# A change to a kernel

A Trainium2 kernel in raw Bass. Each change is traced through the code before it is run; then its result is given, and at the end why.

## The inputs

From the reference program:

~~~python
D_MODEL = 1024
BATCH = 1
SEQ = 256
DEPTH = 2
N_A_LAYERS = DEPTH // 2
N_B_LAYERS = DEPTH - N_A_LAYERS
N_DENSE = (DEPTH + 1) // 2
N_MOE = DEPTH // 2
DN_HEADS = 8
DN_DK = 128
DN_DV = 128
DN_CONV = 4
DN_CHUNK = 64
SW_Q_HEADS = 16
SW_KV_HEADS = 4
SW_HEAD_DIM = 64
SW_WINDOW = 128
SW_BLOCK = 128
D_FF = 2816
N_EXPERTS = 8
TOP_K = 2
D_EXPERT = 2816
DEEP_ALPHA = (2 * DEPTH) ** 0.25
DEEP_BETA = (8 * DEPTH) ** -0.25
LN_EPS = 1e-5
RMS_EPS = 1e-6
kernel_name = "yoco_deltanet_swa_sink_alibi_moe_deepnorm"
_drawn_inputs = setup_inputs
def setup_inputs(seed: int = 0) -> dict:
    key = jax.random.key(seed)
    ks = jax.random.split(key, 20)
    f32 = jnp.float32
    D = D_MODEL
    def nrm(k, shape, scale):
        return jax.random.normal(k, shape, f32) * scale
    dn_in_width = 2 * DN_HEADS * DN_DK + 2 * DN_HEADS * DN_DV + 2 * DN_HEADS
    dt = jnp.exp(jax.random.uniform(ks[3], (N_A_LAYERS, DN_HEADS), f32,
                                    math_log(1e-3), math_log(1e-1)))
    dt_bias = dt + jnp.log(-jnp.expm1(-dt))
    n_kv = SW_KV_HEADS * SW_HEAD_DIM
    w_k = nrm(ks[7], (D, n_kv), D ** -0.5)
    w_v = nrm(ks[8], (D, n_kv), D ** -0.5 * DEEP_BETA)
    return {
        "x": jax.random.normal(ks[0], (BATCH, SEQ, D), f32),
        "dn_w_in": nrm(ks[1], (N_A_LAYERS, D, dn_in_width), D ** -0.5),
        "dn_conv_w": nrm(ks[2], (N_A_LAYERS, DN_CONV, 2 * DN_HEADS * DN_DK + DN_HEADS * DN_DV), DN_CONV ** -0.5),
        "dn_a_log": jnp.log(jax.random.uniform(ks[4], (N_A_LAYERS, DN_HEADS), f32, 1.0, 16.0)),
        "dn_dt_bias": dt_bias,
        "dn_norm_w": 1.0 + nrm(ks[5], (N_A_LAYERS, DN_DV), 0.02),
        "dn_w_out": nrm(ks[6], (N_A_LAYERS, DN_HEADS * DN_DV, D), (DN_HEADS * DN_DV) ** -0.5 * DEEP_BETA),
        "w_kv_shared": jnp.concatenate([w_k, w_v], axis=1),
        "sw_w_q": nrm(ks[9], (N_B_LAYERS, D, SW_Q_HEADS * SW_HEAD_DIM), D ** -0.5),
        "sw_sinks": nrm(ks[10], (N_B_LAYERS, SW_Q_HEADS), 1.0),
        "sw_w_out": nrm(ks[11], (N_B_LAYERS, SW_Q_HEADS * SW_HEAD_DIM, D), (SW_Q_HEADS * SW_HEAD_DIM) ** -0.5 * DEEP_BETA),
        "ffn_w_gu": nrm(ks[12], (N_DENSE, D, 2 * D_FF), D ** -0.5),
        "ffn_w_down": nrm(ks[13], (N_DENSE, D_FF, D), D_FF ** -0.5 * DEEP_BETA),
        "moe_w_router": nrm(ks[14], (N_MOE, D, N_EXPERTS), D ** -0.5),
        "moe_w_gu": nrm(ks[15], (N_MOE, N_EXPERTS, D, 2 * D_EXPERT), D ** -0.5),
        "moe_w_down": nrm(ks[16], (N_MOE, N_EXPERTS, D_EXPERT, D), D_EXPERT ** -0.5 * DEEP_BETA),
        "ln_g": 1.0 + nrm(ks[17], (DEPTH, 2, D), 0.02),
        "ln_b": nrm(ks[18], (DEPTH, 2, D), 0.02),
    }
def setup_inputs(seed=0):
    import zlib
    import numpy as np
    out = dict(_drawn_inputs(seed))
    spreads = {}
    factors = {'dn_norm_w': 8.0, 'sw_sinks': 4.658}
    for name, (base, spread) in spreads.items():
        noise = np.random.default_rng([zlib.crc32(name.encode()), seed]).standard_normal(out[name].shape)
        drawn = base * np.exp(spread * noise) if base else spread * noise
        out[name] = __import__('jax').numpy.asarray(drawn.astype(out[name].dtype))
    for name, factor in factors.items():
        out[name] = (out[name] * factor).astype(out[name].dtype)
    return out
~~~

## The kernel

This version passes the check below. Parts that the changes do not touch are left out, as marked.

~~~python
from contextlib import ExitStack
import concourse.bass as bass
from concourse import mybir
ALU = mybir.AluOpType
ACT = mybir.ActivationFunctionType
AX = mybir.AxisListType
F32 = mybir.dt.float32
F32R = mybir.dt.float32r
U32 = mybir.dt.uint32
I32 = mybir.dt.int32
P = 128
BIG = 1.0e30
# ... lines 13 to 16 left out
def trunk(nc, x_in, w_in, conv_w, a_log, dt_bias, norm_w, w_out, w_kv, w_q, sinks, w_o, w_gu, w_down,
          w_router, moe_gu, moe_down, ln_g, ln_b, out):
    _, T, D = x_in.shape
    NB = T // P
    KD = D // P
# ... lines 22 to 29 left out
    FF = w_down.shape[1]
    FC = FF // 256
    E = w_router.shape[2]
# ... lines 33 to 41 left out
    U_O = U_Q + 4
    U_MOE = U_O + 4
    CHUNKS = FF // 512 + 1
    GU_E = 4 * (CHUNKS - 1) + 2
    PER_E = GU_E + FC
# ... lines 47 to 52 left out
    with ctx:
        def sb(name, shape, dt=F32, where=None):
            return (where or ctx).enter_context(nc.sbuf_tensor(name, shape, dt))
        def sem(name):
            return ctx.enter_context(nc.semaphore(name))
# ... lines 58 to 63 left out
        ident = sb("ident", [P, P])
# ... lines 65 to 68 left out
        lnsum = sb("lnsum", [P, NB])
# ... lines 70 to 73 left out
        ps = ctx.enter_context(nc.psum_tensor("ps", [P, 8, 512], F32))
# ... lines 75 to 108 left out
        xT_hi = sb("xT_hi", [P, KD, T], F32R)
        xT_lo = sb("xT_lo", [P, KD, T], F32R)
# ... lines 111 to 130 left out
        xg = sb("xg", [P, D])
        xg_hi = sb("xg_hi", [P, KD, P], F32R)
        xg_lo = sb("xg_lo", [P, KD, P], F32R)
        sgE = sb("sgE", [P, 2, 512])
        actE = sb("actE", [P, 2, 512])
        hE_hi = sb("hE_hi", [P, 2 * FC, P], F32R)
# ... lines 137 to 149 stand in the diff
        tied = sb("tied", [P, NB * E, E])
        lgs = sb("lgs", [P, NB, E])
        rank = sb("rank", [P, NB, E])
        pick = sb("pick", [P, 2, NB, E])
        top = sb("top", [P, 2, NB, E])
        m12 = sb("m12", [P, 2, NB, 1])
# ... lines 156 to 162 stand in the diff
        hi_ready, lo_ready, unit_used = sem("hi_ready"), sem("lo_ready"), sem("unit_used")
        x_here, small_here, bcast_here = sem("x_here"), sem("small_here"), sem("bcast_here")
        ln_here, sink_here = sem("ln_here"), sem("sink_here")
        consts = sem("consts")
        turned, turn_hi, turn_lo = sem("turned"), sem("turn_hi"), sem("turn_lo")
        ln_mean, ln_square, ln_var, ln_rstd, ln_done = sem("ln_mean"), sem("ln_square"), sem("ln_var"), sem("ln_rstd"), [sem(f"ln_done{b}") for b in range(NB)]
        conv_step, tap_ready, silu_done = sem("conv_step"), sem("tap_ready"), sem("silu_done")
        z_done, cw_turned, cw_here = sem("z_done"), sem("cw_turned"), sem("cw_here")
        ab_cut, ab_mm, ab_here = sem("ab_cut"), sem("ab_mm"), sem("ab_here")
        g_act, g_dve, g_pe = sem("g_act"), sem("g_dve"), sem("g_pe")
        block0_done, x_scaled = sem("block0_done"), sem("x_scaled")
        q_turned, q_squared, k_squared, ss_here, rk_here = (
            sem(n) for n in ("q_turned", "q_squared", "k_squared", "ss_here", "rk_here"))
        kv_turned, kv_taken = sem("kv_turned"), sem("kv_taken")
        gdiff, gmin, decay_here, dmul = sem("gdiff"), sem("gmin"), sem("decay_here"), sem("dmul")
        kback, kback_taken = sem("kback"), sem("kback_taken")
        kk_mm, kk_taken, kq_taken, kq_decayed = (sem(n) for n in ("kk_mm", "kk_taken", "kq_taken", "kq_decayed"))
        kscaled, qg_here = sem("kscaled"), sem("qg_here")
        inv_id, inv_p, inv_pc, inv_r, inv_rc = (sem(f"inv_{n}") for n in ("id", "p", "pc", "r", "rc"))
        scan_mm, scan_ev = sem("scan_mm"), sem("scan_ev")
        o_mm, o_sq, o_ms, o_rms, o_done = (sem(f"o_{n}") for n in ("mm", "sq", "ms", "rms", "done"))
        zn_done = sem("zn_done")
        ffn_silu, ffn_act, ffn_hi, ffn_lo = sem("ffn_silu"), sem("ffn_act"), sem("ffn_hi"), sem("ffn_lo")
        kB_act, kB_dve, vB_here, qB_here = sem("kB_act"), sem("kB_dve"), sem("vB_here"), sem("qB_here")
        sc_mm, sc_max, sc_exp, sc_prob = sem("sc_mm"), sem("sc_max"), sem("sc_exp"), sem("sc_prob")
        pt_mm, pt_taken, pv_mm, pv_hi, pv_lo = (sem(f"{n}") for n in ("pt_mm", "pt_taken", "pv_mm", "pv_hi", "pv_lo"))
        sc_bias = sem("sc_bias")
        wab_here, wr_here = sem("wab_here"), sem("wr_here")
        xT_act, xT_dve, lg_mm, sel_here, w2_here = (sem(n) for n in ("xT_act", "xT_dve", "lg_mm", "sel_here", "w2_here"))
        w2_arg, pos_mm, route_here = (sem(n) for n in ("w2_arg", "pos_mm", "route_here"))
        oneh_here, row_here, xe_clear, dispatched = (sem(n) for n in ("oneh_here", "row_here", "xe_clear", "dispatched"))
# ... lines 194 to 199 stand in the diff
        dve_chain, act_chain, pool_chain = sem("dve_chain"), sem("act_chain"), sem("pool_chain")
        def columns(w, n0, n1, width):
            return w[:, n0:n1].rearrange("(k p) (c n) -> c p k n", p=P, n=width)
        qkv_v = columns(w_in[0], 0, QKV * P, 256)
        z_v = w_in[0][:, QKV * P:QKV * P + D].rearrange("(a k p) (c n) -> a c p k n", p=P, k=4, n=512)
        out_v = w_out[0].rearrange("(u k p) n -> u p k n", p=P, k=2)
        gu_v = columns(w_gu[0], 0, 2 * FF, 256)
        down_v = w_down[0].rearrange("(u k p) n -> u p k n", p=P, k=2)
        kv_v = columns(w_kv, 0, 2 * HKV * HD, 256)
        q_v = columns(w_q[0], 0, D, 256)
# ... lines 210 to 218 stand in the diff
            return buf[:, j % (RAW if buf is raw else CUT), :]
        def xT_part(buf, s):
            return buf[:, 4 * (s % 2):4 * (s % 2) + 4, (s // 2) * P:(s // 2) * P + P]
        @block.sync
        def _(sp_):
# ... lines 224 to 265 left out
            def experts(p):
                base = U_MOE + p * E * PER_E
# ... lines 268 to 285 left out
        def _(pool):
            n = [0]
            def link(ins):
                n[0] += 1
                ins.then_inc(pool_chain, 1)
            def settle():
                pool.wait_ge(pool_chain, n[0])
            def select(t, op, fill, base, pattern, mult):
                settle()
                link(pool.affine_select(out=t, in_=t, compare_op=op, fill=fill, base=base,
                                        pattern=pattern, channel_multiplier=mult))
# ... lines 297 to 299 left out
            pool.sem_inc(consts, 1)
# ... lines 301 to 327 left out
            pool.sem_inc(consts, 1)
# ... lines 329 to 344 left out
            for c, s in ((0, egl), (1, eg)):
                pool.tensor_tensor(kt[:, c, :, :], kt[:, c, :, :],
                                   s[:, :].unsqueeze(2).to_broadcast([P, H, P]), ALU.mult).then_inc(kscaled, 1)
# ... lines 348 to 356 left out
            for b in range(NB):
                v = zn[:, b, :].rearrange("p (h d) -> p h d", h=H)
                pool.tensor_tensor(v, v, nw[:, :].unsqueeze(1).to_broadcast([P, H, P]), ALU.mult).then_inc(zn_done, 1)
# ... lines 360 to 371 left out
            link(pool.memset(before[:, :, :], 1.0))
            select(before[:, :, :], ALU.is_gt, 0.0, 0, [[1, E], [-1, E]], 0)
            link(pool.iota(iota[:, :], [[1, P]], base=1, channel_multiplier=0, allow_small_or_imprecise_dtypes=True))
            link(pool.memset(xTf[:, 0:4, :], 0.0))
            settle()
# ... lines 377 to 383 stand in the diff
            norm(1)
            link(pool.memset(kT2[64:128, :, 0, :], 0.0))
            link(pool.memset(kT2[0:64, :, 1, :], 0.0))
            settle()
            pool.dma_start(sk[:, :], sinks[0].partition_broadcast(P)).then_inc(sink_here, 16)
            for c, (base, op) in enumerate(((0, ALU.is_ge), (P, ALU.is_gt), (0, ALU.is_ge))):
                d = dist[:, c * P:(c + 1) * P]
                link(pool.iota(d, [[-1, P]], base=base, channel_multiplier=1, allow_small_or_imprecise_dtypes=True))
                if c == 1:
                    select(d, ALU.is_gt, BIG, 0, [[1, P]], -1)
# ... lines 394 to 396 left out
            pool.sem_inc(consts, 1)
# ... lines 398 to 400 left out
            for b in range(NB):
                for i in range(2):
                    pool.indirect_dma_start(xe, bass.IndirectOffsetOnAxis(ap=row[:, i, b, :], axis=0), x[:, b, :], None
                                            ).then_inc(dispatched, 16)
            pool.wait_ge(dispatched, 32 * NB)
            def gathers(p):
                for e in range(E):
                    s = E * p + e
                    if s:
# ... lines 410 to 432 stand in the diff
        def scan_moves():
            vn = vb[:, 0, :, :], vb[:, 1, :, :]
            Wt = Dm[:, 0:H, :]
# ... lines 436 to 439 left out
        def _(act):
            def cut_hi(j, it=0):
                act.wait_ge(raw_in[j % RAW], 32 * (j // RAW + 1) + 32 * (PER_IT // RAW) * it)
                if j >= CUT:
                    act.wait_ge(unit_used, j - CUT + 1 + PER_IT * it)
                act.activation(slot(hi, j), slot(raw, j), ACT.Copy).then_inc(hi_ready, 1)
            def used(j, it=0):
                act.wait_ge(unit_used, j + 1 + PER_IT * it)
            def copy(dst, src, scale=1.0):
                return act.activation(dst, src, ACT.Copy, scale=scale)
            def turn(i):
                for s in range(4):
                    act.wait_ge(turned, 4 * i + s + 1)
                    copy(xT_part(xT_hi, s), ps[:, 4 + s, :].rearrange("p (k t) -> p k t", k=4)).then_inc(turn_hi, 1)
            def deviation(i, b, bank):
                act.wait_ge(ln_mean, 2 * i + b + 1)
                act.activation(ps[:, bank + 2 * b:bank + 2 * b + 2, :].rearrange("p b n -> p (b n)"), x[:, b, :], ACT.Square,
                               scale=1.0 / 32, bias=lnmu32[:, b:b + 1], accum_out=lnvr[:, b:b + 1]).then_inc(ln_square, 1)
                act.wait_ge(ln_square, 2 * i + b + 1)
                act.activation(lnve[:, b:b + 1], lnvr[:, b:b + 1], ACT.Copy, bias=1e-5).then_inc(ln_var, 1)
            act.dma_start(wab[:, :, :], w_in[0][:, QKV * P + D:].rearrange("(k p) n -> p k n", p=P)).then_inc(wab_here, 16)
            act.dma_start(cw_rows[:, :], conv_w[0].rearrange("a (c p) -> (a c) p", p=P)).then_inc(small_here, 16)
            act.wait_ge(wab_here, 16)
            copy(wab_hi[:, :, :], wab[:, :, :]).then_inc(ab_cut, 1)
# ... lines 464 to 466 left out
            copy(cw[:, :], ps[:, 0, 0:TAPS * QKV]).then_inc(cw_here, 1)
# ... lines 468 to 479 left out
            def squares(which, ready_, done, junk):
                for gr in range(4):
                    b, h0 = gr // 2, 4 * (gr % 2)
                    act.wait_ge(ready_, gr + 1)
                    for i in range(4):
                        last = act.activation(junk(gr, i), ps[:, 4 + gr, i * P:(i + 1) * P], ACT.Square,
                                              accum_out=ss[:, which, h0 + i, b:b + 1])
# ... lines 487 to 531 left out
            def take_kq(gr):
                act.wait_ge(kk_mm, gr + 1)
                copy(DT[:, 4 * gr:4 * gr + 4, :], ps[:, 2 * (gr % 2) + 1, :].rearrange("p (h c) -> p h c", h=4)).then_inc(kq_taken, 1)
            def identity(gr):
                act.wait_ge(kq_decayed, gr + 1)
                copy(Tm[:, 4 * gr:4 * gr + 4, :], ident[:, :].unsqueeze(1).to_broadcast([P, 4, P])).then_inc(inv_id, 1)
# ... lines 538 to 543 left out
            for q in range(4, 4 * 7):
                s = slice(4 * (q % 4), 4 * (q % 4) + 4)
                act.wait_ge(inv_p, q - 3)
                copy(Pm[:, s, :], ps[:, 4 + q % 2, :].rearrange("p (h c) -> p h c", h=4)).then_inc(inv_pc, 1)
# ... lines 548 to 552 left out
            def o_squares(gr):
                act.wait_ge(o_mm, gr + 1)
                for i in range(4):
                    n_ = 4 * gr + i
                    last = act.activation(Pm[:, n_, :], ps[:, O_BANK[gr], i * P:(i + 1) * P], ACT.Square,
                                          accum_out=ms[:, n_:n_ + 1])
# ... lines 559 to 574 left out
            def ffn_round(c):
                act.wait_ge(ffn_act, c + 1)
                copy(hT_hi[:, 2 * c:2 * c + 2, :], hf[:, c % 2, :].rearrange("p (m t) -> p m t", m=2)).then_inc(ffn_hi, 1)
# ... lines 578 to 594 left out
            for m in range(2):
                copy(kT2[0:64, 2 * m, 0, :], ps[0:64, m, 0:T]).then_inc(kB_act, 1)
                copy(kT2[64:128, 2 * m, 1, :], ps[0:64, m, 0:T]).then_inc(kB_act, 1)
            cut_hi(U_KV + 1 + AHEAD)
            def queries(u):
                used(U_Q + u)
                for m in range(2):
                    copy(qT[:, 2 * u + m, :], ps[:, Q_BANK[u % 2], m * T:(m + 1) * T],
                         scale=float(HD) ** -0.5).then_inc(qB_here, 1)
            def exps(gi):
                st = gi % 2
                act.wait_ge(sc_max, gi + 1)
                for b in range(NB):
                    for i in range(GQ):
                        s = sS[:, st, i, 0:P] if b == 0 else sS[:, st, i, P:3 * P]
                        act.activation(s, s, ACT.Exp, bias=nmax[:, st, b, i:i + 1],
                                       accum_out=ssum[:, st, b, i:i + 1])
                act.activation(ske[:, st, :, :], ske[:, st, :, :], ACT.Exp).then_inc(sc_exp, 1)
            def turn_probs(gi):
                for r in range(3):
                    n_ = 3 * gi + r
                    act.wait_ge(pt_mm, n_ + 1)
                    copy(pT[:, 4 * r:4 * r + 4, :], ps[:, 4 + n_ % 2, :].rearrange("p (h q) -> p h q", h=4)).then_inc(pt_taken, 1)
            def attended(gi):
                act.wait_ge(pv_mm, gi + 1)
                copy(oT_hi[:, 2 * gi:2 * gi + 2, :], ps[:, 6, :].rearrange("p (k t) -> p k t", k=2)).then_inc(pv_hi, 1)
# ... lines 621 to 645 left out
            def xT_copy(i):
                act.wait_ge(turned, 16 + i + 1)
                copy(xT_part(xTf, i), ps[:, 4 + i, :].rearrange("p (k t) -> p k t", k=4)).then_inc(xT_act, 1)
# ... lines 649 to 651 left out
            def experts(p):
                base = U_MOE + p * E * PER_E
                def round_xg(s):
                    for i in range(2):
                        act.wait_ge(xg_turned, 2 * s + i + 1)
                        copy(xg_hi[:, 4 * i:4 * i + 4, :], ps[:, 6 + i, :].rearrange("p (k s) -> p k s", k=4)).then_inc(xg_hi_here, 1)
                def round_h(s, c):
                    act.wait_ge(ff_turned, CHUNKS * s + c + 1)
                    n_ = 4 if c < CHUNKS - 1 else 2
                    copy(hE_hi[:, 4 * c:4 * c + n_, :], ps[:, 6 + c % 2, 0:n_ * P].rearrange("p (m s) -> p m s", m=n_)).then_inc(h_hi, 1)
                def turn_of(it, last):
                    for b in range(2):
                        s = E * p + b + 2 * it
                        for l in range(PER_E):
                            j = base + PER_E * b + l
                            if not (last and PER_E * b + l + AHEAD >= PER_IT):
                                cut_hi(j + AHEAD, it)
# ... lines 669 to 674 stand in the diff
                                    used(j, it)
                                    act.activation(sgE[:, c % 2, 0:256], ps[:, 2 * (c % 2), 0:256], ACT.Silu).then_inc(silu_here, 1)
                                elif c < CHUNKS - 1 and t == 0 and a == 1:
                                    used(j, it)
                                    act.activation(sgE[:, c % 2, :], ps[:, 2 * (c % 2), :], ACT.Silu).then_inc(silu_here, 1)
                                elif c >= 1 and t == 1 and a == 0:
                                    round_h(s, c - 1)
                            elif l == GU_E:
                                round_h(s, CHUNKS - 2)
                            elif l == GU_E + 2:
                                round_h(s, CHUNKS - 1)
# ... lines 686 to 696 stand in the diff
                        cut_hi(base + l)
                round_xg(E * p)
                if p == 0:
                    act.wait_ge(w2_arg, 1)
                    act.activation(gw[:, :, 1:2], gw[:, :, 0:1], ACT.Exp).then_inc(w2_here, 1)
# ... lines 702 to 705 left out
                    for it in range(TURNS - 1):
                        turn_of(it, False)
                turn_of(TURNS - 1, True)
# ... lines 709 to 714 stand in the diff
                deviation(3, b, 4)
        @block.vector
        def _(dve):
            n = [0]
            def link(ins):
                n[0] += 1
                ins.then_inc(dve_chain, 1)
            def settle():
                dve.wait_ge(dve_chain, n[0])
            def step(ins):
                link(ins)
                settle()
            def cut_lo(j, it=0):
                dve.wait_ge(hi_ready, j + 1 + PER_IT * it)
                dve.tensor_tensor(slot(lo, j), slot(raw, j), slot(hi, j).bitcast(F32), ALU.subtract).then_inc(lo_ready, 1)
            def used(j, it=0):
                dve.wait_ge(unit_used, j + 1 + PER_IT * it)
            def turn(i):
                for s in range(4):
                    dve.wait_ge(turn_hi, 4 * i + s + 1)
                    dve.tensor_tensor(xT_part(xT_lo, s), ps[:, 4 + s, :].rearrange("p (k t) -> p k t", k=4),
                                      xT_part(xT_hi, s).bitcast(F32), ALU.subtract).then_inc(turn_lo, 1)
            def norm(i, bank, last=None):
                def pair(bank, b):
                    return ps[:, bank + 2 * b:bank + 2 * b + 2, :].rearrange("p b n -> p (b n)")
                def mean(b):
                    if bank is not None:
                        if b == 0:
                            dve.wait_ge(block0_done, i + 1)
                        else:
# ... lines 745 to 756 stand in the diff
                    if b == 0:
                        dve.wait_ge(ln_here, 32 * (i + 1))
                    link(dve.scalar_tensor_tensor(out=pair(bank or 0, b), in0=x[:, b, :], scalar=lnmu[:, b:b + 1], in1=lng[:, :],
                                                  op0=ALU.subtract, op1=ALU.mult))
                def finish(b):
                    settle()
# ... lines 763 to 777 stand in the diff
            dve.sem_inc(conv_step, 12)
            dve.sem_inc(act_here, 2)
            dve.sem_inc(h_here, 2)
            dve.wait_ge(ab_cut, 1)
            dve.tensor_tensor(wab_lo[:, :, :], wab[:, :, :], wab_hi[:, :, :].bitcast(F32), ALU.subtract).then_inc(ab_cut, 1)
# ... lines 783 to 787 left out
            def project(u):
                for d in range(1, TAPS):
                    for m in range(2):
# ... lines 791 to 796 left out
                        dve.scalar_tensor_tensor(out=conv[:, t, d:T], in0=ps[:, t % 4, 0:T - d], scalar=cw[:, w:w + 1],
                                                 in1=conv[:, t, d:T], op0=ALU.mult, op1=ALU.add).then_inc(conv_step, 1)
# ... lines 799 to 812 left out
            dve.tensor_scalar(sp[4][:, :, :], sp[3][:, :, :], 1.0, None, ALU.add).then_inc(g_dve, 1)
# ... lines 814 to 833 left out
            dve.tensor_tensor(sp[0][:, 0, :], ps[:, 6, 2 * H:3 * H], G[:, 0, :], ALU.subtract).then_inc(g_dve, 1)
            project(6)
            for gr in range(4):
                s = slice(4 * gr, 4 * gr + 4)
                dve.wait_ge(g_pe, 2 + gr)
                dve.tensor_tensor(Nm[:, s, :], ps[:, 4 + gr, :].rearrange("p (h c) -> p h c", h=4),
                                  over(G[:, gr // 2, 4 * (gr % 2):4 * (gr % 2) + 4]), ALU.subtract).then_inc(gdiff, 1)
# ... lines 841 to 854 left out
            dve.tensor_scalar(ss[:, 1, :, :], ss[:, 1, :, :], 1e-6, None, ALU.add).then_inc(ss_here, 1)
# ... lines 856 to 900 left out
            def mean_square(gr):
# ... lines 902 to 904 left out
                dve.scalar_tensor_tensor(out=ms[:, s], in0=ms[:, s], scalar=1.0 / DK, in1=ss[:, 0, hs, b],
                                         op0=ALU.mult, op1=ALU.add).then_inc(o_ms, 1)
            def gated(gr):
                dve.wait_ge(o_rms, gr + 1)
                for i in range(4):
                    n_ = 4 * gr + i
# ... lines 911 to 928 left out
            def ffn_rest(c):
                dve.wait_ge(ffn_hi, c + 1)
                s = slice(2 * c, 2 * c + 2)
                dve.tensor_tensor(hT_lo[:, s, :], hf[:, c % 2, :].rearrange("p (m t) -> p m t", m=2),
                                  hT_hi[:, s, :].bitcast(F32), ALU.subtract).then_inc(ffn_lo, 1)
# ... lines 934 to 960 left out
            def scores(gi):
# ... lines 962 to 979 left out
                dve.tensor_tensor(ske[:, st, :, :], skb, smax[:, st, :, :], ALU.subtract).then_inc(sc_max, 1)
# ... lines 981 to 988 left out
            def attended(gi):
                dve.wait_ge(pv_hi, gi + 1)
                s = slice(2 * gi, 2 * gi + 2)
                dve.tensor_tensor(oT_lo[:, s, :], ps[:, 6, :].rearrange("p (k t) -> p k t", k=2),
                                  oT_hi[:, s, :].bitcast(F32), ALU.subtract).then_inc(pv_lo, 1)
# ... lines 994 to 1013 left out
            dve.tensor_copy(xT_part(xTf, 3), ps[:, 7, :].rearrange("p (k t) -> p k t", k=4)).then_inc(xT_dve, 1)
            each = [P, NB, E]
# ... lines 1016 to 1026 left out
            step(dve.tensor_tensor(by_block(beaten[:, :, E:2 * E]), by_block(tied[:, :, :]),
                                   before[:, :, :].unsqueeze(1).to_broadcast([P, NB, E, E]), ALU.mult))
            step(dve.tensor_reduce(rank[:, :, :], by_block(beaten[:, :, :]), AX.X, ALU.add))
# ... lines 1030 to 1032 left out
            step(dve.tensor_tensor(place[:, :, :], ps[:, 5, 0:NB * E].rearrange("p (b e) -> p b e", b=NB), sel[:, :, :], ALU.mult))
            for b in range(NB):
                last = dve.tensor_scalar(oneh[:, b, :], iota[:, :], place[:, b, 0:1], None, ALU.is_equal)
            last.then_inc(oneh_here, 1)
            cut_lo(U_O + 2 + AHEAD)
# ... lines 1038 to 1064 stand in the diff
                    for i in range(2):
                        dve.wait_ge(xg_hi_here, 2 * s + i + 1)
                        dve.tensor_tensor(xg_lo[:, 4 * i:4 * i + 4, :], ps[:, 6 + i, :].rearrange("p (k s) -> p k s", k=4),
                                          xg_hi[:, 4 * i:4 * i + 4, :].bitcast(F32), ALU.subtract).then_inc(xg_here, 1)
                def rest_h(s, c):
                    dve.wait_ge(h_hi, CHUNKS * s + c + 1)
                    n_ = 4 if c < CHUNKS - 1 else 2
                    dve.tensor_tensor(hE_lo[:, 4 * c:4 * c + n_, :], ps[:, 6 + c % 2, 0:n_ * P].rearrange("p (m s) -> p m s", m=n_),
                                      hE_hi[:, 4 * c:4 * c + n_, :].bitcast(F32), ALU.subtract).then_inc(h_here, 1)
                def turn_of(it, last):
                    for b in range(2):
                        s = E * p + b + 2 * it
                        for l in range(PER_E):
                            j = base + PER_E * b + l
                            if l < GU_E:
                                c, t, a = chunk_unit(l)
                                if c == CHUNKS - 1 and a == 1:
                                    used(j, it)
# ... lines 1083 to 1085 left out
                                elif c < CHUNKS - 1 and t == 1 and a == 1:
                                    used(j, it)
                                    dve.wait_ge(silu_here, CHUNKS * s + c + 1)
                                    dve.tensor_tensor(actE[:, c % 2, :], sgE[:, c % 2, :], ps[:, 2 * (c % 2) + 1, :],
# ... lines 1090 to 1095 stand in the diff
                            elif l == GU_E:
                                rest_h(s, CHUNKS - 2)
                            elif l == GU_E + 2:
                                rest_h(s, CHUNKS - 1)
                            elif l == GU_E + 5:
                                if not (last and b == 1):
                                    rest_xg(s + 1)
                if p:
                    for l in range(AHEAD):
                        cut_lo(base + l)
# ... lines 1106 to 1109 left out
                    with dve.Fori(0, TURNS - 1) as it:
                        turn_of(it, False)
                else:
# ... lines 1113 to 1123 stand in the diff
            def mm(dst, lhsT, rhs, start, stop):
                return pe.matmul(dst, lhsT, rhs, start=start, stop=stop)
            def ready(j, it=0):
                pe.wait_ge(lo_ready, j + 1 + PER_IT * it)
            def turn(i, src, made=None):
                for s in range(4):
                    if made is not None:
                        made(s)
                    for q in range(4):
                        last = pe.transpose(ps[:, 4 + s, q * P:(q + 1) * P], src(s // 2, 4 * (s % 2) + q), ident[:, :])
# ... lines 1134 to 1146 left out
            def to_channels(j, banks, turned_now=None):
                ready(j)
                w_hi = slot(hi, j).rearrange("p (k n) -> p k n", k=KD)
                w_lo = slot(lo, j).rearrange("p (k n) -> p k n", k=KD)
# ... lines 1151 to 1159 left out
                last.then_inc(unit_used, 1)
            def to_tokens(units, k0, nk, first, final, dsts, a_hi, a_lo, norm_follows=False):
# ... lines 1162 to 1164 left out
                for b in range(NB):
                    t = slice(b * P, b * P + P)
                    for n_, j in enumerate(units):
                        w_hi = slot(hi, j).rearrange("p (k n) -> p k n", k=nk)
                        w_lo = slot(lo, j).rearrange("p (k n) -> p k n", k=nk)
# ... lines 1170 to 1177 left out
                        if b == NB - 1:
                            last.then_inc(unit_used, 1)
# ... lines 1180 to 1187 left out
            pe.transpose(ps[:, 0, 0:TAPS * QKV], cw_rows[:, :], ident[0:TAPS * QKV, 0:TAPS * QKV]).then_inc(cw_turned, 1)
# ... lines 1189 to 1220 left out
            mm(ps[:, 6, 2 * H:3 * H], ones[:, :], g[:, 0, :], True, True).then_inc(g_pe, 1)
# ... lines 1222 to 1269 left out
            def first(q):
# ... lines 1271 to 1273 left out
                for i in range(4):
                    n_ = 4 * (q % 4) + i
                    last = mm(ps[:, 4 + q % 2, i * P:(i + 1) * P], Dm[:, n_, :], Nm[:, n_, :], True, True)
                last.then_inc(inv_p, 1)
            def second(q):
# ... lines 1279 to 1281 left out
                for i in range(4):
                    n_ = 4 * (q % 4) + i
# ... lines 1284 to 1333 left out
            pe.wait_ge(ffn_act, FC - 2)
# ... lines 1335 to 1337 left out
            pe.wait_ge(ffn_lo, FC)
# ... lines 1339 to 1358 left out
            def attend(gi):
                pe.wait_ge(sc_prob, gi + 1)
                for r in range(3):
                    n_ = 3 * gi + r
                    if n_ >= 2:
                        pe.wait_ge(pt_taken, n_ - 1)
# ... lines 1365 to 1429 left out
            mm(ps[:, 5, E:2 * E], ones[:, :], sel[:, 0, :], False, True).then_inc(pos_mm, 1)
# ... lines 1431 to 1442 left out
            def experts(p):
                base = U_MOE + p * E * PER_E
                def turn_xg(s):
                    pe.wait_ge(gathered, 16 * s)
                    for i in range(2):
                        for q in range(4):
                            k = 4 * i + q
                            last = pe.transpose(ps[:, 6 + i, q * P:(q + 1) * P], xg[:, k * P:(k + 1) * P], ident[:, :])
                        last.then_inc(xg_turned, 1)
                def turn_h(s, c):
                    pe.wait_ge(act_here, CHUNKS * s + c + 3)
                    pe.wait_ge(h_here, CHUNKS * s + c + 1)
# ... lines 1455 to 1460 stand in the diff
                        for l in range(PER_E):
                            j = base + PER_E * b + l
                            if l < GU_E:
# ... lines 1464 to 1469 left out
                                w_hi = slot(hi, j).rearrange("p (k n) -> p k n", k=4)
                                w_lo = slot(lo, j).rearrange("p (k n) -> p k n", k=4)
                                dst = ps[:, 2 * (c % 2) + t, :]
                                for kk in range(4):
                                    k = 4 * a + kk
                                    mm(dst, xg_hi[:, k, :], w_hi[:, kk, :], k == 0, False)
                                    mm(dst, xg_hi[:, k, :], w_lo[:, kk, :], False, False)
                                    last = mm(dst, xg_lo[:, k, :], w_hi[:, kk, :], False, k == KD - 1)
# ... lines 1478 to 1491 stand in the diff
                                        for i in range(2):
                                            last = mm(ps[:, 4 + i, :], h[:, k, :], w[:, kk, i * 512:(i + 1) * 512],
                                                      k == 0 and n_ == 0, k == 2 * FC - 1 and n_ == 2)
                                last.then_inc(unit_used, 1)
                                if d == 1:
                                    turn_h(s, CHUNKS - 1)
                                if d == 4 and not (final and b == 1):
# ... lines 1499 to 1505 left out
                else:
                    for it in range(TURNS - 1):
                        turn_of(it, False)
# ... lines 1509 to 1515 stand in the diff
def kernel(**inputs):
    import numpy as np
# ... lines 1518 to 1528 left out
~~~

## The check

Each version is built for the chip and then run in the instruction-level simulator with its race detector on. The run must end, and the outputs must be finite and agree with the reference within bounds. A version can fail by a data race, a semaphore race, a deadlock, NaN or inf, wrong values, a read of memory that it has not written, or a refusal by the build. The simulator fills memory that was never written with NaN and refuses most reads of bytes that still belong to an earlier tile. The race detector takes semaphore waits and drains, with what follows from them, as order. Queue order serves between TensorE's matmuls and transposes, except in the row-tile case below; on another engine it does not order a compute instruction's write after an earlier compute instruction's read, whatever the distance. It also counts as data races, when nothing orders them, two engines on one PSUM bank and 32-partition quadrant, reads included; two matmuls from different row tiles of one tiling mode into one bank and quadrant; and two Pool instructions in which different Q7 cores both read or both write the same 16 partitions, the cores being counted from each operand's start partition. A wait on an engine's compute instruction covers its earlier compute instructions. Most reads of SBUF or PSUM bytes last written under another tensor's name are refused, padding included.

## Change 1, to the kernel above

~~~diff
--- before.py
+++ after.py
@@ -137,13 +137,22 @@
         hE_lo = sb("hE_lo", [P, 2 * FC, P], F32R)
         ysb = sb("ysb", [P, D])
         picked = sb("picked", [P, NB, 2, D])
+        y_hi = xT_hi[:, 0:4, :].rearrange("p (i k) t -> p i (k t)", i=2)
+        y_lo = xT_lo[:, 0:4, :].rearrange("p (i k) t -> p i (k t)", i=2)
+        oneh7 = sb("oneh7", [P, NB, P])
+        onehT = sb("onehT", [P, NB, P], F32R)
         xTf = sb("xTf", [P, KD, T])
         oneh = sb("oneh", [P, NB, P])
         iota = sb("iota", [P, P])
         first_row = sb("first_row", [P, E])
-        prow = sb("prow", [P, 2, NB, E])
-        psum_row = sb("psum_row", [P, 2, NB, 1])
-        row = sb("row", [P, 2, NB, 1], I32)
+        last_place = sb("last_place", [P, E])
+        stored = sb("stored", [P, 2, NB, E])
+        rowno = sb("rowno", [P, 3, NB * E])
+        prow = sb("prow", [P, 6, NB, E])
+        psum_row = sb("psum_row", [P, 6, NB, 1])
+        row = sb("row", [P, 6, NB, 1], I32)
+        gpair = sb("gpair", [P, NB, 2])
+        g7 = sb("g7", [P, NB, 1])
         wr = sb("wr", [P, KD, E])
         before = sb("before", [P, E, E])
         beaten = sb("beaten", [P, NB * E, 2 * E])
@@ -156,7 +165,6 @@
         sel = sb("sel", [P, NB, E])
         gw = sb("gw", [P, NB, 4])
         place = sb("place", [P, NB, E])
-        rowno = sb("rowno", [P, NB, E])
         cmax = sb("cmax", [P, 1])
         cint = sb("cint", [P, 1], I32)
         raw_in = [sem(f"raw_in{i}") for i in range(RAW)]
@@ -194,6 +202,8 @@
         gathered, xg_turned, xg_hi_here, xg_here = (sem(n) for n in ("gathered", "xg_turned", "xg_hi_here", "xg_here"))
         silu_here, act_here, ff_turned, h_hi, h_here = (sem(n) for n in ("silu_here", "act_here", "ff_turned", "h_hi", "h_here"))
         ys_clear = sem("ys_clear")
+        oneh7_here, onehT_mm, y_half, y_hi_here, y_lo_here, spread, spread_added = (
+            sem(n) for n in ("oneh7_here", "onehT_mm", "y_half", "y_hi_here", "y_lo_here", "spread", "spread_added"))
         y_out, y_there, y_free = sem("y_out"), sem("y_there"), sem("y_free")
         picked_here = [sem(f"picked_here{b}") for b in range(NB)]
         out_done = sem("out_done")
@@ -210,9 +220,10 @@
         o_v = w_o[0].rearrange("(u k p) n -> u p k n", p=P, k=2)
         mgu_v = moe_gu[0].rearrange("e (a k p) n -> a e p k n", p=P, k=4)
         xe = nc.dram_tensor("xe", [E * 2 * P, D], F32).ap()
-        ys = nc.dram_tensor("ys", [E * 2 * P, D], F32).ap()
+        ys = nc.dram_tensor("ys", [E * 2 * P + P, D], F32).ap()
+        NO_ROW = E * 2 * P
         xe_v = xe.rearrange("(e q s) d -> q e s d", q=2, s=P)
-        ys_v = ys.rearrange("(e q s) d -> q e s d", q=2, s=P)
+        ys_v = ys[0:NO_ROW, :].rearrange("(e q s) d -> q e s d", q=2, s=P)
         mdown_v = moe_down[0].rearrange("e (u k p) n -> u e p k n", p=P, k=2)
         block = ctx.enter_context(nc.Block())
         def slot(buf, j):
@@ -377,7 +388,11 @@
             zeros = xTf[:, 0:4, :].rearrange("p k t -> p (k t)").unsqueeze(1)
             pool.dma_start(xe.rearrange("(r s) d -> s r d", s=P), zeros.to_broadcast([P, 2 * E, D])).then_inc(xe_clear, 16)
             pool.dma_start(ys_v[1].rearrange("e s d -> s e d"), zeros.to_broadcast([P, E, D])).then_inc(ys_clear, 16)
-            link(pool.iota(first_row[:, :], [[2 * P, E]], base=-1, channel_multiplier=0, allow_small_or_imprecise_dtypes=True))
+            pool.dma_start(ys[NO_ROW - 2 * P:NO_ROW - P, :], xTf[:, 0:4, :].rearrange("p k t -> p (k t)")).then_inc(ys_clear, 16)
+            pool.dma_start(ys[NO_ROW:NO_ROW + P, :], xTf[:, 0:4, :].rearrange("p k t -> p (k t)")).then_inc(ys_clear, 16)
+            link(pool.memset(last_place[:, :], float(P)))
+            select(last_place[:, :], ALU.is_ge, 0.0, E - 2, [[-1, E]], 0)
+            link(pool.iota(first_row[:, :], [[2 * P, E]], base=-1 - NO_ROW, channel_multiplier=0, allow_small_or_imprecise_dtypes=True))
             pool.dma_start(wr[:, :, :], w_router[0].rearrange("(k p) e -> p k e", p=P)).then_inc(wr_here, 16)
             settle()
             pool.sem_inc(consts, 1)
@@ -410,23 +425,23 @@
                         pool.wait_ge(xg_turned, 2 * s)
                         pool.dma_start(xg[:, :], xe_v[p][e]).then_inc(gathered, 16)
                     if e >= 2:
-                        pool.wait_ge(y_there, 16 * (s - 1))
+                        pool.wait_ge(y_there, 16 * (s - 1 - p))
                         pool.sem_inc(y_free, 1)
-                for s in range(E * p + E - 1, E * p + E + 1):
-                    pool.wait_ge(y_there, 16 * s)
+                for n_ in range(E * p + E - 1 - p, E * p + E):
+                    pool.wait_ge(y_there, 16 * n_)
                     pool.sem_inc(y_free, 1)
+                for b in range(NB):
+                    for i in range(2):
+                        pool.indirect_dma_start(picked[:, b, i, :], None, ys,
+                                                bass.IndirectOffsetOnAxis(ap=row[:, 2 + 2 * p + i, b, :], axis=0)
+                                                ).then_inc(picked_here[b], 16)
             pool.sem_inc(y_free, 1)
+            pool.wait_ge(ys_clear, 48)
             gathers(0)
             pool.wait_ge(route_here, 1)
             full = pool.value_load(cint[0:1, 0:1], min_val=0, max_val=T)
             with pool.If(full > P):
                 gathers(1)
-            pool.wait_ge(ys_clear, 16)
-            for b in range(NB):
-                for i in range(2):
-                    pool.indirect_dma_start(picked[:, b, i, :], None, ys,
-                                            bass.IndirectOffsetOnAxis(ap=row[:, i, b, :], axis=0)
-                                            ).then_inc(picked_here[b], 16)
             norm(3)
         Q_BANK = (3, 7)
         O_BANK = (6, 7, 2, 3)
@@ -669,6 +684,9 @@
                             if p == 0 and last and b == 0 and l == GU_E + 8:
                                 act.wait_ge(dispatched, 32 * NB)
                                 copy(x[:, :, :], x[:, :, :], scale=ALPHA).then_inc(x_scaled, 1)
+                            if p == 0 and it == 0 and b == 0 and l == 6:
+                                act.wait_ge(onehT_mm, 1)
+                                copy(onehT[:, :, :], ps[:, 5, 0:NB * P].rearrange("p (b t) -> p b t", b=NB)).then_inc(y_out, 1)
                             if l < GU_E:
                                 c, t, a = chunk_unit(l)
                                 if c == CHUNKS - 1 and a == 1:
@@ -686,11 +704,11 @@
                             elif l == GU_E + 5:
                                 if not (last and b == 1):
                                     round_xg(s + 1)
-                            elif l == PER_E - 1:
-                                act.wait_ge(y_free, s + 1)
+                            elif l == PER_E - 1 and not (p == 0 and last and b == 1):
+                                act.wait_ge(y_free, s + 1 - p)
                                 used(j, it)
                                 copy(ysb[:, :], ps[:, 4:6, :].rearrange("p b n -> p (b n)")).then_inc(y_out, 1)
-                                act.wait_ge(y_out, s + 2)
+                                act.wait_ge(y_out, s + 3)
                                 act.dma_start(ys_v[p][b + 2 * it], ysb[:, :]).then_inc(y_there, 16)
                 if p:
                     for l in range(AHEAD):
@@ -709,6 +727,12 @@
             experts(0)
             act.wait_ge(route_here, 1)
             full = act.value_load(cint[0:1, 0:1], min_val=0, max_val=T)
+            for i in range(2):
+                if i == 0:
+                    act.wait_ge(y_half, 1)
+                else:
+                    used(U_MOE + E * PER_E - 1)
+                copy(y_hi[:, i, :], ps[:, 4 + i, :]).then_inc(y_hi_here, 1)
             with act.If(full > P):
                 experts(1)
             for b in range(NB):
@@ -745,12 +769,6 @@
                             used(last)
                         step(dve.scalar_tensor_tensor(out=x[:, b, :], in0=x[:, b, :], scalar=ALPHA, in1=pair(bank, b),
                                                       op0=ALU.mult, op1=ALU.add, accum_out=lnsum[:, b:b + 1]))
-                    else:
-                        dve.wait_ge(picked_here[b], 32)
-                        step(dve.scalar_tensor_tensor(out=x[:, b, :], in0=picked[:, b, 0, :], scalar=gw[:, b, 2:3],
-                                                      in1=x[:, b, :], op0=ALU.mult, op1=ALU.add))
-                        step(dve.scalar_tensor_tensor(out=x[:, b, :], in0=picked[:, b, 1, :], scalar=gw[:, b, 3:4],
-                                                      in1=x[:, b, :], op0=ALU.mult, op1=ALU.add, accum_out=lnsum[:, b:b + 1]))
                     dve.tensor_scalar(lnmu32[:, b:b + 1], lnsum[:, b:b + 1], -1.0 / (32 * D), None, ALU.mult).then_inc(ln_mean, 1)
                     step(dve.tensor_scalar(lnmu[:, b:b + 1], lnsum[:, b:b + 1], 1.0 / D, None, ALU.mult))
                 def centre(b):
@@ -763,15 +781,18 @@
                     dve.wait_ge(ln_rstd, 2 * i + b + 1)
                     dve.scalar_tensor_tensor(out=x[:, b, :], in0=pair(bank or 0, b), scalar=lnrs[:, b:b + 1], in1=lnb[:, :],
                                              op0=ALU.mult, op1=ALU.add).then_inc(ln_done[b], 1)
-                mean(0)
-                centre(0)
                 if bank is None:
+                    mean(0)
                     mean(1)
+                    centre(0)
+                    centre(1)
                     finish(0)
                 else:
+                    mean(0)
+                    centre(0)
                     finish(0)
                     mean(1)
-                centre(1)
+                    centre(1)
                 finish(1)
             def over(v, width=P):
                 return v.unsqueeze(2).to_broadcast([P, v.shape[1], width])
@@ -1038,27 +1059,40 @@
             def route():
                 for i in range(2):
                     link(dve.tensor_scalar(pick[:, i, :, :], rank[:, :, :], float(i), None, ALU.is_equal))
-                link(dve.tensor_tensor(rowno[:, :, :], place[:, :, :], first_row[:, :].unsqueeze(1).to_broadcast(each), ALU.add))
+                where = rowno[:, 0, :].rearrange("p (b e) -> p b e", b=NB)
+                link(dve.tensor_tensor(where, place[:, :, :], first_row[:, :].unsqueeze(1).to_broadcast(each), ALU.add))
+                link(dve.tensor_tensor(stored[:, 0, :, :], place[:, :, :], last_place[:, :].unsqueeze(1).to_broadcast(each), ALU.is_le))
+                link(dve.tensor_scalar(stored[:, 1, :, :], place[:, :, :], float(P), None, ALU.is_gt))
                 settle()
+                step(dve.tensor_tensor(rowno[:, 1:3, :], stored[:, :, :, :].rearrange("p q b e -> p q (b e)"),
+                                       rowno[:, 0:1, :].to_broadcast([P, 2, NB * E]), ALU.mult))
+                link(dve.tensor_tensor(prow[:, :, :, :].rearrange("p (q i) b e -> p q i (b e)", i=2),
+                                       pick[:, :, :, :].rearrange("p i b e -> p i (b e)").unsqueeze(1).to_broadcast([P, 3, 2, NB * E]),
+                                       rowno[:, :, :].unsqueeze(2).to_broadcast([P, 3, 2, NB * E]), ALU.mult))
                 for i in range(2):
-                    link(dve.tensor_tensor(prow[:, i, :, :], pick[:, i, :, :], rowno[:, :, :], ALU.mult))
                     link(dve.tensor_tensor(top[:, i, :, :], pick[:, i, :, :], lgs[:, :, :], ALU.mult))
                 dve.wait_ge(pos_mm, 2)
                 link(dve.tensor_reduce(cmax[:, :], ps[:, 4, 2 * E:3 * E], AX.X, ALU.max))
                 settle()
                 dve.sem_inc(y_out, 1)
+                link(dve.tensor_reduce(psum_row[:, :, :, :], prow[:, :, :, :], AX.X, ALU.add))
                 for i in range(2):
-                    link(dve.tensor_reduce(psum_row[:, i, :, :], prow[:, i, :, :], AX.X, ALU.add))
                     link(dve.tensor_reduce(m12[:, i, :, :], top[:, i, :, :], AX.X, ALU.add))
                 dve.tensor_copy(cint[:, :], cmax[:, :]).then_inc(route_here, 1)
                 settle()
+                step(dve.tensor_scalar(psum_row[:, :, :, :], psum_row[:, :, :, :], float(NO_ROW), None, ALU.add))
                 dve.tensor_copy(row[:, :, :, :], psum_row[:, :, :, :]).then_inc(row_here, 1)
                 dve.tensor_tensor(gw[:, :, 0:1], m12[:, 1, :, :], m12[:, 0, :, :], ALU.subtract).then_inc(w2_arg, 1)
+                for b in range(NB):
+                    last = dve.tensor_scalar(oneh7[:, b, :], iota[:, :], place[:, b, E - 1:E], None, ALU.is_equal)
+                last.then_inc(oneh7_here, 1)
                 cut_lo(U_O + 3 + AHEAD)
                 dve.wait_ge(w2_here, 1)
                 step(dve.tensor_scalar(gw[:, :, 2:3], gw[:, :, 1:2], 1.0, None, ALU.add))
                 step(dve.reciprocal(gw[:, :, 2:3], gw[:, :, 2:3]))
                 step(dve.tensor_tensor(gw[:, :, 3:4], gw[:, :, 1:2], gw[:, :, 2:3], ALU.mult))
+                step(dve.tensor_tensor(gpair[:, :, :], pick[:, :, :, E - 1].rearrange("p i b -> p b i"), gw[:, :, 2:4], ALU.mult))
+                link(dve.tensor_reduce(g7[:, :, :], gpair[:, :, :], AX.X, ALU.add))
             def experts(p):
                 base = U_MOE + p * E * PER_E
                 def rest_xg(s):
@@ -1090,6 +1124,8 @@
                                                       ALU.mult).then_inc(act_here, 1)
                             if not (last and PER_E * b + l + AHEAD >= PER_IT):
                                 cut_lo(j + AHEAD, it)
+                            if p == 0 and last and b == 1 and l in (12, 14, 16, 18):
+                                add_picked(*divmod((l - 12) // 2, 2))
                             if l < GU_E:
                                 if 1 <= c < CHUNKS - 1 and t == 1 and a == 0:
                                     rest_h(s, c - 1)
@@ -1113,11 +1149,31 @@
                     for it in range(TURNS - 1):
                         turn_of(it, False)
                 turn_of(TURNS - 1, True)
+            def add_picked(b, i, **sums):
+                dve.wait_ge(picked_here[b], 32)
+                dve.wait_ge(x_scaled, 1)
+                step(dve.scalar_tensor_tensor(out=x[:, b, :], in0=picked[:, b, i, :], scalar=gw[:, b, 2 + i:3 + i],
+                                              in1=x[:, b, :], op0=ALU.mult, op1=ALU.add, **sums))
             experts(0)
             full = dve.value_load(cint[0:1, 0:1], min_val=0, max_val=T)
+            for i in range(2):
+                dve.wait_ge(y_hi_here, i + 1)
+                last = dve.tensor_tensor(y_lo[:, i, :], ps[:, 4 + i, :], y_hi[:, i, :].bitcast(F32), ALU.subtract)
+                last.then_inc(y_lo_here, 1)
+            dve.wait_ge(y_lo_here, 2)
+            dve.sem_inc(y_out, 1)
+            for b in range(NB):
+                dve.wait_ge(spread, b + 1)
+                dve.scalar_tensor_tensor(out=x[:, b, :], in0=ps[:, 2 * b:2 * b + 2, :].rearrange("p i n -> p (i n)"),
+                                         scalar=g7[:, b, :], in1=x[:, b, :], op0=ALU.mult, op1=ALU.add,
+                                         accum_out=lnsum[:, b:b + 1]).then_inc(spread_added, 1)
+            dve.wait_ge(spread_added, 2)
             with dve.If(full > P):
                 experts(1)
-            dve.wait_ge(x_scaled, 1)
+                for b in range(NB):
+                    dve.wait_ge(picked_here[b], 64)
+                    add_picked(b, 0)
+                    add_picked(b, 1, accum_out=lnsum[:, b:b + 1])
             norm(3, None)
         @block.tensor
         def _(pe):
@@ -1455,6 +1511,13 @@
                     for m in range(4 if c < CHUNKS - 1 else 2):
                         last = pe.transpose(ps[:, 6 + c % 2, m * P:(m + 1) * P], actE[:, c % 2, m * P:(m + 1) * P], ident[:, :])
                     last.then_inc(ff_turned, 1)
+                def last_unit(w_hi, w_lo):
+                    for i in range(2):
+                        for kk in range(2):
+                            k = 2 * FC - 2 + kk
+                            for n_, (h, w) in enumerate(((hE_hi, w_hi), (hE_hi, w_lo), (hE_lo, w_hi))):
+                                last = mm(ps[:, 4 + i, :], h[:, k, :], w[:, kk, i * 512:(i + 1) * 512], False, kk == 1 and n_ == 2)
+                        last.then_inc(y_half if i == 0 else unit_used, 1)
                 def turn_of(it, final):
                     for b in range(2):
                         s = E * p + b + 2 * it
@@ -1478,14 +1541,22 @@
                                 last.then_inc(unit_used, 1)
                                 if c >= 1 and t == 0 and a == 1:
                                     turn_h(s, c - 1)
+                                if p == 0 and it == 0 and b == 0 and l == 5:
+                                    pe.wait_ge(oneh7_here, 1)
+                                    for bb in range(NB):
+                                        last = pe.transpose(ps[:, 5, bb * P:(bb + 1) * P], oneh7[:, bb, :], ident[:, :])
+                                    last.then_inc(onehT_mm, 1)
                             else:
                                 d = l - GU_E
                                 pe.wait_ge(h_here, CHUNKS * s + d // 2 + 3)
                                 if d == 0:
-                                    pe.wait_ge(y_out, s + 1)
+                                    pe.wait_ge(y_out, s + 2)
                                 ready(j, it)
                                 w_hi = slot(hi, j).rearrange("p (k n) -> p k n", k=2)
                                 w_lo = slot(lo, j).rearrange("p (k n) -> p k n", k=2)
+                                if p == 0 and final and b == 1 and l == PER_E - 1:
+                                    last_unit(w_hi, w_lo)
+                                    continue
                                 for kk in range(2):
                                     k = 2 * d + kk
                                     for n_, (h, w) in enumerate(((hE_hi, w_hi), (hE_hi, w_lo), (hE_lo, w_hi))):
@@ -1509,7 +1580,14 @@
                 turn_of(TURNS - 1, True)
             experts(0)
             full = pe.value_load(cint[0:1, 0:1], min_val=0, max_val=T)
+            for b in range(NB):
+                for i in range(2):
+                    pe.wait_ge(y_lo_here, i + 1)
+                    mm(ps[:, 2 * b + i, :], onehT[:, b, :], y_hi[:, i, :], True, False)
+                    last = mm(ps[:, 2 * b + i, :], onehT[:, b, :], y_lo[:, i, :], False, True)
+                last.then_inc(spread, 1)
             with pe.If(full > P):
+                pe.wait_ge(spread_added, 2)
                 experts(1)
 _INS = ["x", "dn_w_in", "dn_conv_w", "dn_a_log", "dn_dt_bias", "dn_norm_w", "dn_w_out", "w_kv_shared", "sw_w_q",
         "sw_sinks", "sw_w_out", "ffn_w_gu", "ffn_w_down", "moe_w_router", "moe_w_gu", "moe_w_down", "ln_g", "ln_b"]
~~~

### Trace

1. The diff, hunk by hunk.
- Buffers: `y_hi`/`y_lo` become views of `xT_hi`/`xT_lo`. New are `oneh7`, `onehT`, `last_place`, `stored`, `gpair`, `g7`; `rowno`, `prow`, `psum_row`, `row` grow.
- Semaphores: seven new ones (`oneh7_here` to `spread_added`).
- DRAM: `ys` gains 128 rows, `NO_ROW = 2048`.
- Pool constants: two more zero DMAs on `ys_clear`; `last_place`; new `first_row` base.
- Pool `gathers`: new `y_there` counts, gathers into `picked` per pass, `ys_clear` threshold 48.
- ACT: `onehT` copy from bank 5, no store for s=7, thresholds `s + 1 - p` and `s + 3`, `y_hi` copies from banks 4 and 5.
- DVE `norm`: the picked sums leave `mean`; order changed for `bank is None`.
- DVE `route`: six row sets, `oneh7`, `g7`.
- DVE experts: `add_picked` at l = 12, 14, 16, 18; `y_lo`; the spread sum into `x`; four more `add_picked` calls inside `dve.If(full > P)`.
- PE: `last_unit`, transposes into bank 5, `y_out >= s + 2`, spread matmuls into banks 0 to 3.

2. Row arithmetic. `first_row` is 256e - 1 - 2048. `last_place` is kept where E-2-e >= 0, so it is 128 for e <= 6 and 0 for e = 7. For e=3, place 5: where = 768-2049+5 = -1276. Set q=0 gives -1276+2048 = 772, the dispatch row; q=1 gives 772; q=2 gives 0+2048 = `NO_ROW`, a zero row. For e=7, place 5: q=1 gives `NO_ROW`, which fits the on-chip path. For e=7, place 130: q=2 gives 1792+129 = 1921, inside `ys_v[1][7]`. `row[:, 2 + 2 * p + i]` picks the matching sets. All values are small integers, exact in fp32. The largest index, 2048, is inside the 2176 rows.

3. Are all rows gathered written? `ys_v[1]`, rows 1792 to 1919 and rows 2048 to 2175 are zeroed by three DMAs of +16, and `pool.wait_ge(ys_clear, 48)` needs all. Pass 0 rows come from seven stores, and the gathers follow `y_there >= 112`. Covered.

4. Store counts. Constants: CHUNKS = 6, GU_E = 22, FC = 11, PER_E = 33. Pool gives `y_free` one at the start, six in e=2..7, then `range(7, 8)` one: 8 after pass 0. ACT s=0 needs 1, s=6 needs 7, which follows `y_there >= 96`, store 5 done. Pass 1: s=8 needs 8, present. e=2 waits 16*(10-1-1) = 128, which is 7+1 stores, giving 9, what s=9 needs. `range(14, 16)` waits 224 and 240; s=15 needs 15, which comes after store 14. Closed.

5. `y_out`. DVE gives 1 in `route`, ACT gives 1 with the `onehT` copy. PE s=0 needs 2, ACT s=0 after its copy needs 3. After s=6 the value is 9. DVE adds one after `y_lo_here` 2, giving 10, and PE s=8 needs s+2 = 10. ACT s=8 needs 11 after its own copy. No wait can be met by a different set of increments, since each next increment depends on the preceding wait.

6. Bank 5 at s=0, l=5. PE waits `oneh7_here`, which DVE issues after its reads of `pos_mm` results. ACT copies after `onehT_mm`; PE writes banks 4 and 5 again only at d=0 behind `y_out >= 2`. The same wait puts the `onehT` write before its later matmul reads. No collision.

7. `last_unit`. Bank 4 finishes first and raises `y_half`; bank 5 raises `unit_used`, the 264th MoE unit. ACT waits `used(U_MOE + E * PER_E - 1)`, the same count. ACT reads bank 4 while PE writes bank 5: different banks. `start=False` continues the groups begun at d=0. k runs over 20 and 21, the last two h columns.

8. Could `add_picked` at s=7, l=12 hang? It needs `picked_here[b] >= 32`, hence store 6. That store is ACT's l=32 of s=6 and depends on PE's unit of s=6, whose `lo_ready` DVE has already given, since it cuts ahead. Pool's xg gather for s=7 was issued before its wait for store 5. `x_scaled` is raised at s=6, l=30. No cycle.

9. Spread matmuls. Banks 0 to 3 last held gate and up sums, read by ACT and DVE before `act_here`, which PE awaited in `turn_h`. `y_lo_here` orders `y_hi` as well. DVE waits `spread` b+1, reads one PSUM operand and one SBUF operand, and `g7` was written long before, behind later settles. xe rows are cleared, so unused slots stay finite. The PE rewrite of these banks in the second pass waits `spread_added >= 2`.

10. xTf as the zero source now has two more DMA readers on `ys_clear`. ACT later overwrites it in `xT_copy`. The printed wait there is only `turned`; whichever wait orders it with the zero DMAs is left out, so nothing is claimed.

11. DVE chain counting across the branch. `link` does `n[0] += 1` in Python and `ins.then_inc(dve_chain, 1)` at run time; `settle` waits `dve_chain >= n[0]`. The new `add_picked` uses `step`, which is link plus settle. Its four calls in the last turn of `experts(0)` are unconditional: count and semaphore agree, say both N. Then come four more calls, under `with dve.If(full > P):`, two per b. Python traces that body once regardless, so n[0] becomes N+4. Does the semaphore also become N+4? Only when the branch runs.

12. Does anything before `norm(3, None)` even this out? After the If comes `norm(3, None)` directly. The semaphore has no other increment in an else branch, and `n[0]` is not restored. `mean(0)` issues `lnmu32`, then `step(dve.tensor_scalar(lnmu...))`: the increment makes N+1, n[0] is N+5, and the wait is for N+5. DVE is the only engine that adds to `dve_chain` and it is stopped. Before the change the printed branch body, `experts(1)`, shows no `link` or `step`; its increments are on `lo_ready`, `act_here`, `h_here`, `xg_here`.

13. Is the branch taken for these inputs? `full` is the largest expert count. There are 256 tokens with two choices each over 8 experts: mean 64. Taking the branch needs 129 or more, over half of all tokens on one expert. The router weights are plain normal and the tokens are layer-normalised with mostly independent content; the enlarged `dn_norm_w` adds some shared direction, but doubling a count past the mean is unlikely. The branch is most probably skipped.

14. Consequence: ACT waits `ln_mean` for `deviation(3, 0, 4)`. The first increment arrives, but DVE never reaches `mean(1)`, `centre` or `finish`, so `ln_done` never comes and the output DMAs have no data. The run stops with waits outstanding. If the branch were taken, the counts would match.

15. Weighing. Rows, `y_out`, `y_free`, banks and new operands close on printed lines. The xTf ordering is left out and could hide an earlier race. The fault in view is the four `dve_chain` increments that exist only inside the If while n[0] counts them always; with at most 128 tokens on every expert it is certain on every schedule. The forecast is a hang in `norm(3, None)` on DVE.

Verdict before the run: it deadlocks (chance of passing: 7 in 100).

### Result

The version deadlocked.

~~~text
DeadlockException: Deadlock detected!
simulate(): machine quiescent with 11 timeline(s) still parked — deadlock:
  Core 0: DVE waits for an instruction of its own.
  The program has branches, so an instruction said to be still to come may never run.
  Core 0: DVE is stuck at I-6952 (TensorScalarPtr, kernel.py:772): dve_chain (Sem225) is 108 and must be >= 112. DVE I-6953 (TensorScalarPtr, kernel.py:773) would add 1, but comes 1 instruction after this wait, on the same engine; 2 more instructions would add to it.
  Core 0: ACT is stuck at I-4671 (Activation, kernel.py:471): ln_mean (Sem118) is 7 and must be >= 8. DVE I-6952 (TensorScalarPtr, kernel.py:772) would add 1, but DVE is stuck at it.
  Core 0: PE is stuck at I-16599 (EventSemaphore, just after kernel.py:1181): barrier_Pool_Activation_PE_DVE_SP_release (Sem97) is 0 and must be >= 1. PL I-16606 (EventSemaphore) would add 4, but comes 4 instructions after I-2206, where PL is stuck.
  Core 0: SP is stuck at I-1915 (DMACopy, kernel
~~~

## Trying a fix

Steps 11 and 12 found it: four `step` calls under `dve.If(full > P)` raise `n[0]` without running. The message's DVE `dve_chain` 108 against 112 is their N+1 against N+5; ACT's `ln_mean` 7 against 8 follows. The SP line is cut. The repair supplies branch-local order.

~~~diff
--- before.py
+++ after.py
@@ -1126,5 +1126,5 @@
                                 cut_lo(j + AHEAD, it)
                             if p == 0 and last and b == 1 and l in (12, 14, 16, 18):
-                                add_picked(*divmod((l - 12) // 2, 2))
+                                step(add_picked(*divmod((l - 12) // 2, 2)))
                             if l < GU_E:
                                 if 1 <= c < CHUNKS - 1 and t == 1 and a == 0:
@@ -1153,6 +1153,6 @@
                 dve.wait_ge(picked_here[b], 32)
                 dve.wait_ge(x_scaled, 1)
-                step(dve.scalar_tensor_tensor(out=x[:, b, :], in0=picked[:, b, i, :], scalar=gw[:, b, 2 + i:3 + i],
-                                              in1=x[:, b, :], op0=ALU.mult, op1=ALU.add, **sums))
+                return dve.scalar_tensor_tensor(out=x[:, b, :], in0=picked[:, b, i, :], scalar=gw[:, b, 2 + i:3 + i],
+                                                in1=x[:, b, :], op0=ALU.mult, op1=ALU.add, **sums)
             experts(0)
             full = dve.value_load(cint[0:1, 0:1], min_val=0, max_val=T)
@@ -1173,6 +1173,8 @@
                 for b in range(NB):
                     dve.wait_ge(picked_here[b], 64)
-                    add_picked(b, 0)
-                    add_picked(b, 1, accum_out=lnsum[:, b:b + 1])
+                    add_picked(b, 0).then_inc(spread_added, 1)
+                    dve.wait_ge(spread_added, 2 * b + 3)
+                    add_picked(b, 1, accum_out=lnsum[:, b:b + 1]).then_inc(spread_added, 1)
+                    dve.wait_ge(spread_added, 2 * b + 4)
             norm(3, None)
         @block.tensor
~~~

Both paths now reach `norm(3, None)` with `dve_chain` equal to `n[0]`. In the branch `spread_added` climbs from 2 to 6, each addition waited for; PE's wait for 2 stays safe, because these increments follow DVE's own wait for 2. The four sums in `experts(0)` keep `step`. No memory is added. What remains is a race or wrong value behind the deadlock, or a clash in left-out lines; the printed counts and banks close. Chance of passing: 84 in 100.

The patched version passed the check.

The run confirms that the counts agree when the branch is skipped and that the deadlock hid no fault on that path. The failing run showed the branch skipped for these inputs, so the new `spread_added` increments and waits up to 6 rest on reading alone, and the patched version was not run on a chip. The patch cures the fault. It gives up nothing: each sum in the branch is still waited for, as `step` did.

## Why change 1 failed

`link` adds to `n[0]` in Python for every instruction traced, while `dve_chain` rises only when the instruction runs; on every path to a later `settle`, work counted this way must therefore run or its increments must be made up. The rule comes from the code and the message. Before the change these sums sat in `mean`, outside any branch. A chip would hang as well when the branch is skipped, because only DVE adds to `dve_chain` and it is stopped at this wait; the Trainium skill's page on debugging hangs lists unsatisfiable semaphore waits as a cause.

The trace in hindsight. The forecast was right. Steps 11 and 12 decided it, and the message gives N as 107. Step 14 holds in its main point: the run stops before `finish`, with `mean(1)` never done.

Step 13 was an estimate of the routing; the gap of exactly four shows that the branch was skipped. Step 10 stayed open because the lines that order `xTf` are left out; the patched version keeps the same zero DMAs and passed. Step 8 relied on DVE cutting ahead by `AHEAD`, whose value is left out. Step 12 judged `experts(1)` by its printed body only, and the gap of four bears it out.

To carry over. When work that uses a build-time counter paired with a semaphore moves into a runtime branch, compare the count with the semaphore on the path that skips the branch, at the first later wait. A semaphore whose increments in the branch are awaited only inside the branch avoids the mismatch.
